# A change to a kernel

A Trainium2 kernel in Tile. Each change is traced through the code before it is run; then its result is given, and at the end why.

## The inputs

From the reference program:

~~~python
D_MODEL = 1024
BATCH = 1
SEQ = 1024
DEPTH = 1
N_MEM = 256
EPS = 1e-6
HEAD_DIM = 64
DIL_PATTERNS = ((128, 1), (512, 4), (2048, 16))
N_GROUPS = len(DIL_PATTERNS)
ATTN_SLOTS = 4
ATTN_HEADS = N_GROUPS * ATTN_SLOTS
ATTN_WIDTH = ATTN_HEADS * HEAD_DIM
ATTN_OUT = ATTN_SLOTS * HEAD_DIM
ROT_DIM = HEAD_DIM // 4
ROPE_THETA = 500000.0
CONV_WIDTH = 768
CONV_K = 3
MEM_HEADS = 4
MEM_HEAD_DIM = 128
MEM_WIDTH = MEM_HEADS * MEM_HEAD_DIM
N_BRANCH = 3
IN_SIZES = (ATTN_WIDTH, ATTN_WIDTH, ATTN_WIDTH, CONV_WIDTH, CONV_WIDTH, CONV_WIDTH,
            MEM_WIDTH, N_BRANCH * D_MODEL)
IN_COLS = sum(IN_SIZES)
IN_SPLITS = tuple(int(c) for c in np.cumsum(IN_SIZES)[:-1])
N_EXPERT_GROUPS = 4
EXPERTS_PER_GROUP = 8
N_EXPERTS = N_EXPERT_GROUPS * EXPERTS_PER_GROUP
TOP_K = 2
EXPERT_FF = 512
MOE_BLOCK = 256
kernel_name = 'hybrid_dilated_conv_mem_hmoe_block'
~~~

The reference program's inputs, by name, type and shape:

~~~text
x: float32 [1, 1024, 1024]
mem: float32 [1, 256, 1024]
positions: int32 [1, 1024]
g_mix: float32 [1, 1024]
g_mem: float32 [1, 1024]
w_in: float32 [1, 1024, 8192]
g_qn_attn: float32 [1, 64]
g_kn_attn: float32 [1, 64]
w_conv: float32 [1, 3, 768]
w_mem_kv: float32 [1, 1024, 1024]
g_qn_mem: float32 [1, 128]
g_kn_mem: float32 [1, 128]
w_proj_attn: float32 [1, 256, 1024]
w_proj_conv: float32 [1, 768, 1024]
w_proj_mem: float32 [1, 512, 1024]
w_out: float32 [1, 1024, 1024]
g_ffn: float32 [1, 1024]
w_router_group: float32 [1, 1024, 4]
b_router_group: float32 [1, 4]
w_router_expert: float32 [1, 1024, 32]
b_router_expert: float32 [1, 32]
w_gate: float32 [1, 32, 1024, 512]
w_up: float32 [1, 32, 1024, 512]
w_down: float32 [1, 32, 512, 1024]
~~~

## The kernel

This version passes the check below. Parts that the changes do not touch are left out, as marked.

~~~python
import math
from fractions import Fraction
from contextlib import ExitStack
import numpy as np
import concourse.bass as bass
import concourse.tile as tile
from concourse import mybir
from concourse.masks import make_identity
from concourse._compat import with_exitstack
F32 = mybir.dt.float32
F32R = mybir.dt.float32r
BF = mybir.dt.bfloat16
I32 = mybir.dt.int32
U32 = mybir.dt.uint32
AF = mybir.ActivationFunctionType
OP = mybir.AluOpType
# ... lines 17 to 19 left out
P = 128
S = 1024
D = 1024
NT = S // P
KT = D // P
# ... lines 25 to 27 left out
HD = 64
# ... lines 29 to 42 left out
class WStream:
# ... lines 44 to 48 left out
    def add(self, shape, loads):
        self.specs.append((shape, loads))
# ... lines 51 to 84 left out
    def done(self, i, k=1):
# ... lines 86 to 88 left out
        self.pump(k)
    def pump(self, k=1):
        while k > 0 and self.n_split < min(len(self.specs), self.n_done + self.hl_bufs):
            self._split()
            k -= 1
class Emit:
# ... lines 95 to 97 left out
    def later(self, n, fn, first=False):
        self.q.insert(0 if first else len(self.q), (self.t + n, fn))
    def _due(self, all_=False):
        while True:
            for k, (t, fn) in enumerate(self.q):
# ... lines 103 to 108 left out
    def unit(self, fn):
        fn()
        self.t += 1
        self._due()
# ... lines 113 to 117 left out
def tile_hybrid_block(ctx, tc, x, mem, positions, g_mix, g_mem, w_in, g_qn_attn, g_kn_attn,
                      w_conv, w_mem_kv, g_qn_mem, g_kn_mem, w_proj_attn, w_proj_conv,
# ... lines 120 to 124 left out
    mem = mem[0]
# ... lines 126 to 134 left out
    m8 = ctx.enter_context(tc.tile_pool(name="m8", bufs=2))
# ... lines 136 to 140 left out
    hbuf = dram.tile([S, D], F32, name="hbuf")
    kv_d = dram.tile([P, 2 * D], F32, name="kv_d")
    tab_d = [dram.tile([CAP * NE, 2], F32, name=f"tab_d{k}") for k in range(NTB)]
    E = Emit()
    def a8(name, dt=F32):
        return bigA.tile([P, 2, 1024], dt, name=name, tag="a8")
    def b8(name, dt=F32):
        return bigB.tile([P, 2, 1024], dt, name=name, tag="b8")
# ... lines 149 to 155 left out
        return small.tile(shape, dt, name=name, tag=name, **({"bufs": bufs} if bufs else {}))
    def bc_rows(ap, n):
        return bass.AP(tensor=ap.tensor, offset=ap.offset, ap=[[0, P], [1, n]])
    def rsqrt(ss, n, inv_d):
        a = st([P, n], f"rq_a{n}")
        nc.vector.tensor_scalar(a, ss, inv_d, EPS, op0=OP.mult, op1=OP.add)
        y = st([P, n], f"rq_y{n}")
        nc.vector.tensor_scalar(y.bitcast(I32), a.bitcast(I32), -0.5, float(0x5F3759DF),
                                op0=OP.mult, op1=OP.add)
        t = st([P, n], f"rq_t{n}")
        for _ in range(3):
            nc.vector.scalar_tensor_tensor(t, y, -0.5, y, op0=OP.mult, op1=OP.mult)
            nc.vector.tensor_tensor(t, t, a, OP.mult)
            nc.vector.scalar_tensor_tensor(y, t, 1.5, y, op0=OP.add, op1=OP.mult)
        return y
    def rsqrt_pool(ss, n, inv_d):
        a, y, t = (st([P, n], f"rp_{c}{n}", bufs=1) for c in "ayt")
        nc.gpsimd.tensor_scalar(a, ss, inv_d, EPS, op0=OP.mult, op1=OP.add)
        nc.gpsimd.tensor_scalar(y.bitcast(I32), a.bitcast(I32), -0.5, float(0x5F3759DF),
                                op0=OP.mult, op1=OP.add)
        for _ in range(3):
            nc.gpsimd.tensor_tensor(t, y, y, OP.mult)
            nc.gpsimd.tensor_tensor(t, t, a, OP.mult)
            nc.gpsimd.tensor_scalar(t, t, -0.5, 1.5, op0=OP.mult, op1=OP.add)
            nc.gpsimd.tensor_tensor(y, y, t, OP.mult)
        return y
# ... lines 182 to 185 left out
        nc.tensor.matmul(ps, lhsT=ll, rhs=rh, start=False, stop=last)
    def split(hi, lo, src, g=None):
        if g is None:
            nc.scalar.activation(hi, src, AF.Copy)
            nc.vector.tensor_tensor(lo, src, hi.bitcast(F32), OP.subtract)
        else:
            nc.scalar.activation(hi, src, AF.Copy, scale=g)
            nc.vector.scalar_tensor_tensor(lo, src, g, hi.bitcast(F32), op0=OP.mult, op1=OP.subtract)
# ... lines 194 to 201 stand in the diff
    ws = WStream(nc, wraw, whl, 5, 8)
    w_in_k = w_in.rearrange("(k p) c -> p k c", p=P)
    def blk(wk, k0, nk, c0, ncol):
        return ws.add([nk, ncol], [(0, nk * ncol, (nk, ncol), wk[:, k0:k0 + nk, c0:c0 + ncol])])
    W = {}
    def plan_qk(g):
        W["qk", g] = []
        for kt in range(KT):
            W["qk", g].append(ws.add([2, 256], [
                (0, 256, (256,), w_in_k[:, kt, C_Q + g * 256:C_Q + (g + 1) * 256]),
                (256, 512, (256,), w_in_k[:, kt, C_K + g * 256:C_K + (g + 1) * 256])]))
    def plan_proj(b, wp, nk):
        wpk = wp.rearrange("(k p) c -> p k c", p=P)
        W["proj", b] = []
        for cb in range(4):
            gch = [blk(w_in_k, 2 * c, 2, C_GATE + b * 1024 + cb * 256, 256) for c in range(4)]
            pch = [blk(wpk, 2 * c, 2, cb * 256, 256) for c in range(nk // 2)]
            W["proj", b].append((gch, pch))
    def plan_conv():
        W["conv"] = []
        for j in range(6):
            W["conv"].append([ws.add([3, 128], [
                (0, 384, (3, 128),
                 w_in_k[:, kt, C_CONV:C_CONV + 2304].rearrange("p (s c) -> p s c", s=3)
                 [:, :, j * 128:(j + 1) * 128])]) for kt in range(KT)])
    def plan_wide(key, wk, c0):
        W[key] = [blk(wk, kt, 1, c0, 512) for kt in range(KT)]
# ... lines 229 to 240 stand in the diff
                  for cb in range(4)]
    w_pa_k = w_proj_attn.rearrange("(k p) c -> p k c", p=P)
    W["proj0"] = [blk(w_pa_k, 0, 2, cb * 256, 256) for cb in range(4)]
    plan_conv()
    plan_proj(1, w_proj_conv, 6)
    plan_wide("qm", w_in_k, C_QM)
    plan_proj(2, w_proj_mem, 4)
    w_out_k = w_out.rearrange("(k p) c -> p k c", p=P)
    for h in range(2):
        plan_wide(("out", h), w_out_k, h * 512)
    MH = 128
    msc = MH ** -0.5
# ... lines 253 to 256 left out
    def head_norm(pool, ps, g_tile, bufs):
        sq = smb("sq")
        nc.scalar.activation(sq, ps, AF.Square)
        ss = st([P, 4], "ss4")
        nc.vector.tensor_reduce(ss, sq.rearrange("p (h d) -> p h d", d=MH), AX.X, OP.add)
        y = rsqrt(ss, 4, 1.0 / MH)
        qn = pool.tile([P, 4, MH], F32, name="mqn", tag="mqn", bufs=bufs)
        nc.vector.tensor_tensor(qn, ps.rearrange("p (h d) -> p h d", d=MH),
                                y[:, :, None].to_broadcast([P, 4, MH]), OP.mult)
        nc.gpsimd.tensor_tensor(qn, qn, g_tile[:, None, :].to_broadcast([P, 4, MH]), OP.mult)
# ... lines 267 to 286 stand in the diff
        square(ssx_[half], i, xrow[4 * half + i])
    def x_scale(half):
        y = rsqrt(ssx_[half], 4, 1.0 / D)
        for i in range(4):
            r = xrow[4 * half + i]
            if i % 2:
                nc.scalar.activation(r, r, AF.Copy, scale=y[:, i:i + 1])
            else:
                nc.vector.tensor_scalar(r, r, y[:, i:i + 1], None, op0=OP.mult)
    def x_piece(half, kt):
        o = slice(half * 512, (half + 1) * 512)
        p = trb() if kt % 2 else smb()
        for a in range(4):
            nc.tensor.transpose(p[:, a * P:(a + 1) * P], xrow[4 * half + a][:, kt * P:(kt + 1) * P],
                                ident)
        split(hT[kt][:, 0, o], hT[kt][:, 1, o], p, gT[:, 0, kt:kt + 1])
    csg = atc.tile([P, 2, 2, NT, 16], F32, name="csg")
    def rope_tables():
        pi_ = t0.tile([P, NT], I32, name="posi")
# ... lines 306 to 314 left out
        def parts(unit, bits, n):
            c, rem = [], unit
            for _ in range(n):
                q = Fraction(2) ** (math.floor(math.log2(float(rem))) - bits + 1)
                v = int(rem / q) * q
                c.append(float(v))
# ... lines 321 to 327 left out
        def turns(n, a, unit):
            nc.gpsimd.tensor_scalar(n, a, float(1 / unit), MAGIC, op0=OP.mult, op1=OP.add)
# ... lines 330 to 349 left out
        def sines():
# ... lines 351 to 357 left out
            for s in range(2):
                for c, v in ((0, n2), (1, n1)):
                    nc.gpsimd.tensor_tensor(
                        csg[:, s, c].rearrange("p t (a e) -> p t a e", a=2),
                        v[:, :, None, :].to_broadcast([P, NT, 2, 8]),
                        gqk[:, s, 0:ROT].rearrange("p (a e) -> p a e", a=2)[:, None]
                        .to_broadcast([P, NT, 2, 8]), OP.mult)
        return sines
    og = {}
    jp = atc.tile([P, 256], F32, name="jp")
    maskI = atc.tile([P, 256], F32, name="maskI")
    maskE = atc.tile([P, 128], F32, name="maskE")
    mask3 = atc.tile([P, 128], F32, name="mask3")
    gkm = atc.tile([P, 1], F32, name="gkm")
    wc = const.tile([P, 6, 3], F32, name="wc")
# ... lines 373 to 378 stand in the diff
            nc.gpsimd.dma_start(gcol[h * HD + ROT:(h + 1) * HD, s_:s_ + 1],
                                g_[0, ROT:HD].rearrange("(p c) -> p c", c=1))
# ... lines 381 to 388 stand in the diff
        nc.vector.tensor_scalar(maskE[64:128], jp[64:128, :128], 0.0, None, op0=OP.is_le)
        nc.gpsimd.iota(par, pattern=[[1, 128]], base=128, channel_multiplier=-1)
        nc.vector.tensor_scalar(par, par, 1, None, op0=OP.bitwise_and)
# ... lines 392 to 398 stand in the diff
    qT, kT, vv, statg = {}, {}, {}, {}
    def qk_chain(g, t, ps):
        dil = DILS[g]
        sq = smb("sq")
        nc.scalar.activation(sq, ps, AF.Square)
        ss = st([P, 8], "ss8")
        nc.vector.tensor_reduce(ss, sq.rearrange("p (h d) -> p h d", d=HD), AX.X, OP.add)
        y = rsqrt(ss, 8, 1.0 / HD)
        qn = atp.tile([P, 8, HD], F32, name="qn", tag="qn", bufs=3)
        nc.vector.tensor_tensor(qn, ps.rearrange("p (h d) -> p h d", d=HD),
                                y[:, :, None].to_broadcast([P, 8, HD]), OP.mult)
        rot = qn.rearrange("p (s h) d -> p s h d", s=2)[:, :, :, 0:ROT]
        rA = atp.tile([P, 2, 4, ROT], F32, name="rA", tag="rA", bufs=1)
        rB = atp.tile([P, 2, 4, ROT], F32, name="rB", tag="rB", bufs=1)
        for o_, c in ((rA, 0), (rB, 1)):
            nc.gpsimd.tensor_tensor(o_, rot, csg[:, :, c, t][:, :, None, :].to_broadcast([P, 2, 4, ROT]),
# ... lines 415 to 417 left out
        def tp():
# ... lines 419 to 421 left out
            qf = qn.rearrange("p h d -> p (h d)")
            for c in range(4):
                nc.tensor.transpose(p[:, c * P:(c + 1) * P], qf[:, c * P:(c + 1) * P], ident)
            n = P // dil
            L = S // dil
            for c, dst in ((0, qT[g]), (1, kT[g])):
                src = p[:, 2 * c * P:2 * (c + 1) * P].rearrange("p (a i r) -> p a r i", a=2, r=dil)
                d = dst.rearrange("p a (r i) -> p a r i", r=dil)[:, :, :, t * n:(t + 1) * n]
                if c == 0:
# ... lines 431 to 446 stand in the diff
                    mm3(ps, hcols(kt, slice(t * P, (t + 1) * P)), (w[:, 0], w[:, 1]),
                        kt == 0, kt == KT - 1)
                    if t == NT - 1:
                        ws.done(W["qk", g][kt], kt % 2)
                    if (g, t) == (0, 0) and kt + 4 < KT:
                        x_piece(0, kt + 4)
                        x_square(1, kt)
                        ws.pump()
                    if g == 0 and t in (2, 3) and kt % 2:
                        x_piece(1, 4 * (t - 2) + kt // 2)
# ... lines 457 to 463 stand in the diff
                ws.pump()
            return u
        return [unit(t) for t in range(NT)]
    def v_units(g, cuts=()):
        dil = DILS[g]
        vts = {}
        def turn(p, ct, T):
# ... lines 471 to 477 left out
        def keep(ct, hf, ps):
            if dil < 8:
                vts[ct, hf] = atp.tile([P, 512], F32, name="vT", tag="vT", bufs=3)
                nc.scalar.activation(vts[ct, hf], ps, AF.Copy)
                return
            for k in range(2):
                def f(k=k):
                    if hf == 0:
                        vts[ct, k] = atp.tile([P, 512], F32, name="vT", tag="vT", bufs=3)
# ... lines 487 to 492 left out
                if k:
                    E.later(0, f)
                else:
                    f()
        def tp(ct, q):
# ... lines 498 to 511 left out
        def unit(ct, hf):
            o = slice(hf * 512, (hf + 1) * 512)
            def gen():
                ps = bank()
                for kt in range(KT):
                    w = ws.get(W["v", g][kt // 2])
                    c = (kt % 2) * 256 + ct * P
                    mm3(ps, (w[:, 0, c:c + P], w[:, 1, c:c + P]), hcols(kt, o), kt == 0, kt == KT - 1)
                    if ct == 1 and hf == 1 and kt % 2:
                        ws.done(W["v", g][kt // 2], 0)
                    if kt in cuts:
                        yield
                keep(ct, hf, ps)
                if hf == 1:
                    for q in range(2):
                        E.later(2 * q + 2 if cuts else q + 1, tp(ct, q))
                ws.pump()
                yield
            g_ = gen()
            return [lambda: next(g_)] * (len(cuts) + 1)
        return [unit(ct, hf) for ct in range(2) for hf in range(2)]
    memT, mrs = [], []
    def mem_rows(kp):
        if kp == 0:
            memT.extend([b8("memT", F32R), b8("memT", F32R)])
        p = trb()
        for b_ in range(2):
            for a in range(2):
                kt = 2 * kp + b_
                nc.tensor.transpose(p[:, (2 * b_ + a) * P:(2 * b_ + a + 1) * P],
                                    xm[:, a, kt * P:(kt + 1) * P], ident)
        for b_ in range(2):
            kt = 2 * kp + b_
            v_ = memT[kt // 4].rearrange("p s (k m) -> p s k m", k=4)
            split(v_[:, 0, kt % 4], v_[:, 1, kt % 4], p[:, b_ * 256:(b_ + 1) * 256],
                  gT[:, 1, kt:kt + 1])
        if kp == 3:
# ... lines 549 to 556 stand in the diff
            for kt in range(KT):
                w = ws.get(W[key][kt])
                v_ = memT[kt // 4].rearrange("p s (k m) -> p s k m", k=4)
                c = slice(m_ * P, (m_ + 1) * P)
                mm3(ps, (v_[:, 0, kt % 4, c], v_[:, 1, kt % 4, c]), (w[:, 0], w[:, 1]),
                    kt == 0, kt == KT - 1)
                if m_ == 1:
                    ws.done(W[key][kt], kt % 2)
                if kt in cuts:
                    yield
            r = mrs[0][:, m_:m_ + 1]
            if key == "mv":
                stg = atp.tile([P, 512], F32, name="stg", tag="stg", bufs=1)
                nc.scalar.activation(stg, ps, AF.Copy, scale=r)
                nc.gpsimd.dma_start(kv_d[:, D + m_ * 512:D + (m_ + 1) * 512], stg)
            else:
                qn = atp.tile([P, 4, MH], F32, name="mkn", tag="qn", bufs=3)
                nc.scalar.activation(qn.rearrange("p h d -> p (h d)"), ps, AF.Copy, scale=r)
                sq = smb("sq")
# ... lines 576 to 584 stand in the diff
                    for h in range(4):
                        nc.tensor.transpose(p[:, h * P:(h + 1) * P], qn[:, h], ident)
                    nc.vector.tensor_scalar(stg, p, gkm[:, 0:1], None, op0=OP.mult)
# ... lines 588 to 603 stand in the diff
        for h in range(nh):
            c = slice(h * nk, (h + 1) * nk)
            nc.vector.tensor_tensor_reduce(out=pt[:, c], in0=ps[h], in1=mask, scale=1.0,
                                           scalar=-3e38, op0=OP.add, op1=OP.max,
                                           accum_out=sg[:, qt, 0, h0 + h:h0 + h + 1])
        nb = st([P, 4], "nb")
        nc.vector.tensor_scalar(nb[:, :nh], sg[:, qt, 0, h0:h0 + nh], -0.125, None, op0=OP.mult)
        for h in range(nh):
            c = slice(h * nk, (h + 1) * nk)
            nc.scalar.activation(pt[:, c], pt[:, c], AF.Exp, bias=nb[:, h:h + 1], scale=0.125,
                                 accum_out=sg[:, qt, 1, h0 + h:h0 + h + 1])
        return pt
    def pT_of(pt):
        p = trb()
        for c in range(4):
            nc.tensor.transpose(p[:, c * P:(c + 1) * P], pt[:, c * P:(c + 1) * P], ident)
        r = atp.tile([P, 512], F32, name="pTs", tag="pTs")
        nc.scalar.activation(r, p, AF.Copy)
        return r
    def att_units(g):
# ... lines 624 to 628 left out
        og[g] = b8(f"og{g}")
# ... lines 630 to 634 left out
        def interior(r, i0, kt0, qt, pr):
            t0_ = r * L + i0
            def u():
# ... lines 638 to 643 left out
                pt = softmax_unit(ps, 2, 256, maskI, qt, 2 * pr, g)
                def pv():
                    r_ = pT_of(pt)
                    def fin():
                        po = smb("po")
                        for h in range(2):
                            for kb in range(2):
                                c = (2 * h + kb) * P
                                nc.tensor.matmul(
                                    po[h * 64:(h + 1) * 64, :P],
                                    lhsT=v[:, kt0 + kb, (2 * pr + h) * 64:(2 * pr + h + 1) * 64],
# ... lines 655 to 661 stand in the diff
            base = r * L
            def u():
                ps = four()
                for h in range(4):
                    for s, (i0, kt_) in enumerate(((L - 64, kt_hi), (0, kt_lo))):
                        nc.tensor.matmul(ps[h][s * 64:(s + 1) * 64],
                                         lhsT=sel(q, h)[:, base + i0:base + i0 + 64],
                                         rhs=sel(k, h)[:, kt_ * P:(kt_ + 1) * P],
                                         start=True, stop=True)
                pt = softmax_unit(ps, 4, P, maskE, qt, 0, g)
                def pv():
                    r_ = pT_of(pt)
                    def fin():
                        po = smb("po")
                        for h in range(4):
                            for s, kt_ in enumerate((kt_hi, kt_lo)):
                                c = (h // 2) * P + s * 64
                                nc.tensor.matmul(
                                    po[(h % 2) * 64:(h % 2 + 1) * 64, c:c + 64],
                                    lhsT=v[:, kt_, h * 64:(h + 1) * 64],
                                    rhs=r_[:, h * P + s * 64:h * P + s * 64 + 64],
                                    start=True, stop=True)
                        pv_ = po[:, :256].rearrange("p (a c) -> p a c", a=2)
# ... lines 685 to 691 stand in the diff
            def u():
                ps = four()
                for h in range(4):
                    nc.tensor.matmul(ps[h],
                                     lhsT=sel(q, h)[:, T * P:(T + 1) * P],
                                     rhs=sel(k, h)[:, T * P:(T + 1) * P], start=True, stop=True)
                pt = softmax_unit(ps, 4, P, mask3, T, 0, g)
                def pv():
                    r_ = pT_of(pt)
                    def fin():
                        po = smb("po")
                        for h in range(4):
                            nc.tensor.matmul(
                                po[(h % 2) * 64:(h % 2 + 1) * 64, (h // 2) * P:(h // 2 + 1) * P],
                                lhsT=v[:, T, h * 64:(h + 1) * 64], rhs=r_[:, h * P:(h + 1) * P],
                                start=True, stop=True)
# ... lines 708 to 714 stand in the diff
            for s in range(7):
                for pr in range(2):
                    interior(0, 64 + 128 * s, s, s, pr)
            edge(0, 7, 0, 7)
        elif g == 1:
            for r in range(4):
                for pr in range(2):
                    interior(r, 64, 2 * r, r, pr)
# ... lines 723 to 742 left out
    def att_group(g, before, fillers, at):
        statg[g] = st([P, NT, 2, 4], "statg", bufs=2)
        for u in qk_units(g):
            E.unit(u)
        for u in before:
            E.unit(u)
        units = att_units(g)
        for i, u in enumerate(units):
            while at and at[0] == i:
                E.unit(fillers.pop(0))
                at.pop(0)
            E.unit(u)
        for u in fillers:
            E.unit(u)
        E.later(4, lambda: put_stats(g))
    oT = {}
    def group_weights(ftp):
# ... lines 760 to 769 left out
        mb = mx[:, :, None, :].to_broadcast([P, NT, 3, 4])
# ... lines 771 to 780 left out
    def combine(ftp, ee, sel, oT1):
# ... lines 782 to 788 left out
        for pr in range(2):
            oT[pr] = b8("oT0", F32R) if pr == 0 else oT1
            for hf in range(2):
# ... lines 792 to 802 left out
                E.later(1 + 2 * pr + hf, u)
    merged = []
    def gate_steps(chunks, jj, o, last, cuts=()):
        pg = bank()
        for kt in range(KT):
            w = ws.get(chunks[kt // 2])
            c = (kt % 2) * 256 + jj * P
            mm3(pg, (w[:, 0, c:c + P], w[:, 1, c:c + P]), hcols(kt, o), kt == 0, kt == KT - 1)
            if last and kt % 2:
                ws.done(chunks[kt // 2])
# ... lines 813 to 817 left out
    def proj_mm(chunks, nk, zT, jj, o, last):
        pp = bank()
        for kt in range(nk):
            w = ws.get(chunks[kt // 2])
# ... lines 822 to 824 left out
            if last and kt % 2:
                ws.done(chunks[kt // 2])
# ... lines 827 to 829 left out
    def gate0(cb, jj, hf, o, last, raw=False, cuts=()):
        g = gate_steps(W["gate0"][cb], jj, o, last, cuts)
        def step():
            next(g)
            ws.pump()
        def end():
            pg = next(g)
            if len(merged) <= cb:
                E.flush()
                merged.append(a8("merged"))
            m_ = merged[cb][:, jj, o]
            if raw:
                nc.scalar.activation(m_, pg, AF.Copy)
                E.later(40, lambda: nc.scalar.activation(m_, m_, AF.Sigmoid))
            else:
                nc.scalar.activation(m_, pg, AF.Sigmoid)
            ws.pump()
        return [step] * len(cuts) + [end]
    def proj0(cb, jj, hf, o, last):
        def u():
            pp = proj_mm([W["proj0"][cb]], 2, oT, jj, o, last)
            m_ = merged[cb][:, jj, o]
            nc.vector.tensor_tensor(m_, pp, m_, OP.mult)
            ws.pump()
        E.unit(u)
    def project(b, nk, zT, tp_, mid=None, gates={}):
        for cb in range(4):
            gch, pch = W["proj", b][cb]
            for jj, hf, o, last in halves:
                def u(jj=jj, hf=hf, o=o, last=last, cb=cb, gch=gch, pch=pch):
# ... lines 860 to 863 left out
                        mid()
                    pp = proj_mm(pch, nk, zT, jj, o, last)
                    m_ = merged[cb][:, jj, o]
                    nc.vector.tensor_tensor(sg, pp, sg, OP.mult)
                    nc.gpsimd.tensor_tensor(m_, m_, sg, OP.add)
                    ws.pump()
                E.unit(u)
# ... lines 871 to 885 stand in the diff
    for u in sum(g0[4:6], []):
        E.unit(u)
    at.close()
    with tc.tile_pool(name="oT1p", bufs=1) as o1p:
        oT1 = o1p.tile([P, 2, S], F32R, name="oT1")
        with tc.tile_pool(name="ftp", bufs=1) as ftp:
            ee, sel = group_weights(ftp)
            for u in sum(g0[6:10], []):
                E.unit(u)
            combine(ftp, ee, sel, oT1)
            for u in sum(g0[10:], []):
                E.unit(u)
            assert not E.q
        for g_ in gate_units:
            proj0(*g_)
    with tc.tile_pool(name="zp", bufs=1) as zp:
        zT = [b8(f"zT{j}", F32R) for j in range(4)]
        zT += [zp.tile([P, 2, S], F32R, name=f"zT{j}", tag=f"zT{j}") for j in range(4, 6)]
        with tc.tile_pool(name="cvp", bufs=1) as cv:
# ... lines 905 to 907 left out
            for j in range(6):
                cxs = {}
                def cpart(s, hf, j=j):
                    ps = bank()
                    o = slice(hf * 512, (hf + 1) * 512)
                    for kt in range(KT):
                        w = ws.get(W["conv"][j][kt])
# ... lines 915 to 917 left out
                        if s == 1 and hf == 1:
                            ws.done(W["conv"][j][kt])
# ... lines 920 to 935 left out
                    ws.pump(2)
                for s in (0, 2, 1):
                    for hf in range(2):
                        E.unit(lambda s=s, hf=hf: cpart(s, hf))
# ... lines 940 to 945 left out
    kvs = mp.tile([P, 2 * D], F32, name="kvs")
    nc.gpsimd.dma_start(kvs, kv_d)
    kmT = kvs[:, 0:D].rearrange("p (h m) -> p h m", h=4)
    vm = kvs[:, D:2 * D].rearrange("p (k c) -> p k c", k=2)
    gqm = mp.tile([P, MH], F32, name="gqm")
    nc.gpsimd.dma_start(gqm, bc_rows(g_qn_mem, MH))
    mpt = mps.enter_context(tc.tile_pool(name="mpt", bufs=2))
    omT = [b8(f"omT{h}", F32R) for h in range(4)]
    mq, mP = {}, {}
    CUTS = (1, 3, 4, 6)
    def mem_q(t):
        ps = bank()
        for kt in range(KT):
            w = ws.get(W["qm"][kt])
            mm3(ps, hcols(kt, slice(t * P, (t + 1) * P)), (w[:, 0], w[:, 1]), kt == 0, kt == KT - 1)
            if t == NT - 1:
                ws.done(W["qm"][kt])
# ... lines 963 to 966 left out
    def mem_qT(t):
        qn = mq.pop(t)
        p = trb()
        for h in range(4):
            nc.tensor.transpose(p[:, h * P:(h + 1) * P], qn[:, h], ident)
# ... lines 972 to 974 left out
    def mem_s(t, qm):
        sps, nbs = [], []
        for hp in range(2):
# ... lines 978 to 984 left out
            sps.append(ps)
            nbs.append(nb)
        def softmax():
            dns = []
            for hp in range(2):
                pt = mpt.tile([P, 512], F32, name="mpP", tag="mpP", bufs=4)
                dn = st([P, 2], "mdn")
                for h in range(2):
                    c = slice(h * 256, (h + 1) * 256)
                    nc.scalar.activation(pt[:, c], sps[hp][:, c], AF.Exp, bias=nbs[hp][:, h:h + 1],
                                         scale=msc, accum_out=dn[:, h:h + 1])
                mP[t, hp] = pt
                dns.append(dn)
            for hp in range(2):
                nc.vector.reciprocal(dns[hp], dns[hp])
                pv_ = mP[t, hp].rearrange("p (h m) -> p h m", h=2)
                nc.gpsimd.tensor_tensor(pv_, pv_, dns[hp][:, :, None].to_broadcast([P, 2, 256]),
                                        OP.mult)
        return softmax
    def mem_pT(t, hp):
        pt = mP.pop((t, hp))
        p = trb()
        for c in range(4):
            nc.tensor.transpose(p[:, c * P:(c + 1) * P], pt[:, c * P:(c + 1) * P], ident)
# ... lines 1009 to 1030 left out
    for t in range(NT + 3):
        def u(t=t):
# ... lines 1033 to 1048 left out
            if b >= 0:
                mem_pv(b, 0, r_)
                carry.append((b, 1, mem_pT(b, 1)))
# ... lines 1052 to 1055 left out
            ws.pump()
        E.unit(u)
    mem_pv(*carry.pop())
    mps.close()
    def msplit(t):
        m_ = m8.tile([P, 2, KT, P], F32R, name="mt", tag="m8")
        for cb in range(4):
            c = slice(2 * cb, 2 * cb + 2)
            split(m_[:, 0, c], m_[:, 1, c], merged[cb][:, :, t * P:(t + 1) * P])
        return m_
# ... lines 1066 to 1069 left out
    iob = post.tile([P, P], BF, name="iob")
    iot = post.tile([P, NE], F32, name="iot")
    tri = post.tile([P, P], BF, name="tri")
    ones = post.tile([P, P], BF, name="ones")
    pcol = post.tile([P, 1], F32, name="pcol")
    aux = post.tile([P, NT, 9], BF, name="aux")
    base = post.tile([P, 9], BF, name="base")
    prio = post.tile([P, 4], F32, name="prio")
    xe = [post.tile([P, D], F32, name=f"xe{i}") for i in range(2)]
    wts = post.tile([P, 2, NT], F32, name="wts")
    pos = post.tile([P, NT, NE], F32, name="pos")
    toti = post.tile([P, 1], I32, name="toti")
    nx = post.tile([P, NE], F32, name="nx")
    idx = post.tile([P, NR], I32, name="idx")
    lw = post.tile([P, NR], F32, name="lw")
    idx2 = post.tile([P, NE], I32, name="idx2")
    tab = post.tile([P, NTB, NE, 2], F32, name="tab")
    tsrc = post.tile([P, NT, 2, 2], F32, name="tsrc")
    tdst = post.tile([P, NT, 2], I32, name="tdst")
# ... lines 1089 to 1094 left out
    gffn = op_.tile([P, D], F32, name="gffn")
    def router_loads():
# ... lines 1097 to 1101 left out
        nc.gpsimd.dma_start(gffn, bc_rows(g_ffn, D))
    def router_consts():
        nc.gpsimd.tensor_tensor(wr, wr, gfT[:, :, None].to_broadcast([P, KT, 36]), OP.mult)
# ... lines 1105 to 1107 left out
        for t_ in xe:
            nc.gpsimd.memset(t_, 0.0)
# ... lines 1110 to 1117 left out
        nc.gpsimd.tensor_copy(aux[:, :, 0], pcol.to_broadcast([P, NT]))
# ... lines 1119 to 1122 left out
        for c in range(2):
            nc.gpsimd.tensor_scalar(tsrc[:, :, c, 0], iot[:, :NT], float(P), -FAR, op0=OP.mult,
                                    op1=OP.add)
            nc.gpsimd.tensor_tensor(tsrc[:, :, c, 0], tsrc[:, :, c, 0],
                                    pcol.to_broadcast([P, NT]), OP.add)
        nc.gpsimd.tensor_scalar(aux[:, :, 1], iot[:, :NT], -64.0, None, op0=OP.add)
        nc.gpsimd.tensor_scalar(prio, iot[:, 0:4], -1.0, 4.0, op0=OP.mult, op1=OP.add)
    E.later(4, router_loads)
    E.later(6, router_consts)
    project(2, 4, omT, pj, first_split, mgates)
    pjs.close()
    gu_v = [w.rearrange("e (p a) f -> e p (a f)", a=8) for w in (w_gate, w_up)]
    dn_v = w_down.rearrange("e (p a) d -> e p (a d)", a=4)
    class XStream:
# ... lines 1137 to 1143 left out
        def add(self, kind, src):
            self.specs.append((kind, src))
# ... lines 1146 to 1149 left out
        def load(self, queue=None):
            kind, src = self.specs[self.n_raw]
            pool, tag = (bigA, "a8")
            if kind == "gu":
                pool, tag = (r8, "r8") if self.count[kind] % 10 < 6 else (bigB, "b8")
            self.count[kind] += 1
            assert len(self.live[kind]) < self.room[kind]
            self.live[kind].append(self.n_raw)
# ... lines 1158 to 1232 left out
    class Routing:
        def __init__(self, pool):
            T = lambda name, sh, dt=F32: pool.tile(sh, dt, name=name)
# ... lines 1236 to 1238 left out
            self.M = T("Mh", [P, 2, NT, NE], BF)
# ... lines 1240 to 1242 left out
        def top2(self, a, b):
# ... lines 1244 to 1247 left out
            nc.vector.tensor_tensor(l_, l_, rsx[:, a:b, None].to_broadcast(bl), OP.mult)
            nc.vector.tensor_tensor(l_, l_, br[:, None, :].to_broadcast(bl), OP.add)
            nc.vector.tensor_reduce(gmx, l_[:, :, 0:4], AX.X, OP.max)
            nc.vector.tensor_tensor(oh, l_[:, :, 0:4], gmx[:, :, None].to_broadcast(b4), OP.is_ge)
            nc.vector.tensor_tensor(oh, oh, prio[:, None, :].to_broadcast(b4), OP.mult)
            gp = st([P, n], f"gp{n}", bufs=1)
            nc.vector.tensor_reduce(gp, oh, AX.X, OP.max)
            nc.vector.tensor_tensor(oh, oh, gp[:, :, None].to_broadcast(b4), OP.is_equal)
            nc.vector.tensor_scalar(oh, oh, -2.0 * NEG, NEG, op0=OP.mult, op1=OP.add)
            nc.vector.tensor_tensor(em, l_[:, :, 4:36].rearrange("p t (g e) -> p t g e", g=4),
                                    oh[:, :, :, None].to_broadcast(b48), OP.min)
# ... lines 1259 to 1265 left out
            for c in range(2):
                nc.vector.tensor_tensor(self.M[:, c, a:b], iot[:, None, :NE].to_broadcast([P, n, NE]),
                                        self.idf[:, a:b, c][:, :, None].to_broadcast([P, n, NE]),
                                        OP.is_equal)
            nc.vector.tensor_tensor(self.M[:, 0, a:b], self.M[:, 0, a:b], self.M[:, 1, a:b], OP.add)
        def ranks(self, meanwhile):
# ... lines 1272 to 1276 left out
            for i in range(NT - 1):
                nc.tensor.matmul(rk[:, i + 1:], lhsT=ones,
                                 rhs=M[:, 0, i][:, None, :].to_broadcast([P, NT - 1 - i, NE]),
# ... lines 1280 to 1283 left out
        def rest(self):
            T = lambda name, sh: st(sh, name, bufs=1)
# ... lines 1286 to 1290 left out
            nc.vector.tensor_tensor(gd, lg[:, :, 0:4], self.gmx[:, :, None].to_broadcast([P, NT, 4]),
# ... lines 1292 to 1318 left out
        def table_rows(self):
            T = lambda name, sh: st(sh, name, bufs=1)
            pm = moe.tile([P, D], F32, name="pm", tag="ye")[:, :NT * NE]
# ... lines 1322 to 1346 left out
    def slot_rows(pool, e, engs):
        RT[e] = []
        for i in range(NT):
            R = pool.tile([P, CAP], BF, name="R", tag="R", bufs=16)
            engs[i % len(engs)].tensor_scalar(R, iob[:, :CAP], pos[:, i, e:e + 1], None, op0=OP.is_equal)
            RT[e].append(R)
# ... lines 1353 to 1360 left out
    def slots(e, weights=True, rows=True):
# ... lines 1362 to 1364 left out
        for i, R in enumerate(RT.pop(e)):
# ... lines 1366 to 1388 left out
    x1 = [b8("x1") for _ in range(4)]
    for i in range(4):
        nc.sync.dma_start(x1[i], x[2 * i * P:2 * (i + 1) * P].rearrange("(a p) d -> p a d", p=P))
    def scale_rows(t, y):
# ... lines 1393 to 1396 left out
        else:
            h2 = op_.tile([P, D], F32, name="h2", tag="h2", bufs=2)
        nc.vector.scalar_tensor_tensor(h2, x1[t // 2][:, t % 2], y, gffn, op0=OP.mult, op1=OP.mult)
        nc.scalar.dma_start(hbuf[t * P:(t + 1) * P], h2)
    def tail(t, hf):
# ... lines 1402 to 1408 left out
        def norm(t0_, rsqrt=rsqrt, eng=nc.vector):
            n = t + 1 - t0_
            ss = st([P, n], f"ss{n}")
            eng.tensor_tensor(ss, ssx[:, t0_:t + 1, 0], ssx[:, t0_:t + 1, 1], OP.add)
            y = rsqrt(ss, n, 1.0 / D)
            eng.tensor_copy(rsx[:, t0_:t + 1], y)
            def scale():
                for i in range(n):
                    scale_rows(t0_ + i, y[:, i:i + 1])
            return scale
        def tp():
# ... lines 1420 to 1438 left out
        return norm, tp
    route = Routing(post)
    late = {}
    for hf in range(2):
        for t in range(NT):
            def u(t=t, hf=hf):
# ... lines 1445 to 1447 left out
                m_ = mts.pop((hf, t))
                ps = bank()
                for kt in range(KT):
                    w = ws.get(W["out", hf][kt])
                    mm3(ps, (m_[:, 0, kt], m_[:, 1, kt]), (w[:, 0], w[:, 1]),
                        kt == 0, kt == KT - 1)
                    if t == NT - 1:
                        ws.done(W["out", hf][kt])
                    if kt == 5 and "tp" in late:
                        late["lgt"] = late.pop("tp")()
# ... lines 1458 to 1468 left out
                norm, late["tp"] = tail(t, hf)
                if hf == 1 and t in (4, 6):
                    route.top2(*((0, 4) if t == 4 else (4, 6)))
                if hf == 1 and t == 6:
                    late["scale"] = norm(6, rsqrt_pool, nc.gpsimd)
                elif hf == 1 and t == 7:
                    late["norm"] = norm
                elif hf == 1 and t % 2:
                    late["scale"] = norm(t - 1)
                ws.pump()
# ... lines 1479 to 1481 left out
            E.unit(u)
    E.flush()
    ops.close()
    dense.close()
# ... lines 1486 to 1488 left out
    lgt = late["tp"]()
    late["norm"](7)()
# ... lines 1491 to 1506 left out
    def xeT(e):
        v = xe[e % 2][:CAP].rearrange("p (c a) -> p a c", a=KT)
        t = m8.tile([P, 2, KT, CAP], F32R, name="xT", tag="m8")
        for q in range(2):
# ... lines 1511 to 1513 left out
            pv = p.rearrange("p (a c) -> p a c", a=4)
            split(t[:, 0, 4 * q:4 * q + 4], t[:, 1, 4 * q:4 * q + 4], pv)
# ... lines 1516 to 1538 left out
    def actT_e(e):
# ... lines 1540 to 1545 left out
        pv = p.rearrange("p (a c) -> p a c", a=4)
        split(s_[:, 0], s_[:, 1], pv[:, 0:2])
        nc.scalar.activation(t, pv[:, 2:4], AF.Copy)
        AT[e] = t, s_
    def down_e(e):
# ... lines 1551 to 1553 left out
        for a, ch in enumerate(chs):
# ... lines 1555 to 1565 left out
        y = moe.tile([P, D], F32, name="ye", tag="ye")[:CAP]
# ... lines 1567 to 1607 left out
    c8s.close()
    def overflow():
        ov = ExitStack()
        op_ = ov.enter_context(tc.tile_pool(name="ovf", bufs=1))
        T = lambda name, sh, dt=F32: op_.tile(sh, dt, name=name)
# ... lines 1613 to 1615 left out
        for k_ in (1, 2, 4, 8, 16):
            nc.vector.tensor_copy(cu2, cum)
            nc.vector.tensor_tensor(cum[:, k_:], cu2[:, k_:], cu2[:, :NE - k_], OP.add)
# ... lines 1619 to 1625 left out
        with tc.For_i(0, n_ovf, 1):
# ... lines 1627 to 1639 left out
            nc.vector.tensor_tensor(pe_, pos, oh[:, None, :].to_broadcast([P, NT, NE]), OP.mult)
# ... lines 1641 to 1645 left out
            for i in range(NT):
                R = op_.tile([P, P], BF, name="o_R", tag="o_R", bufs=2)
# ... lines 1648 to 1655 left out
            gi = T("o_gi", [P, 1], I32)
# ... lines 1657 to 1660 left out
            wi = T("o_wi", [P, 2], I32)
# ... lines 1662 to 1688 left out
            for src in (g_r, u_r):
# ... lines 1690 to 1695 left out
                gu.append(ps)
# ... lines 1697 to 1712 left out
            y = T("o_y", [P, D])
# ... lines 1714 to 1721 left out
        ov.close()
    overflow()
_INS = ['x', 'mem', 'positions', 'g_mix', 'g_mem', 'w_in', 'g_qn_attn', 'g_kn_attn', 'w_conv',
        'w_mem_kv', 'g_qn_mem', 'g_kn_mem', 'w_proj_attn', 'w_proj_conv', 'w_proj_mem', 'w_out',
        'g_ffn', 'w_router_group', 'b_router_group', 'w_router_expert', 'b_router_expert',
        'w_gate', 'w_up', 'w_down']
_OUTS = [((1, S, D), 'float32')]
def kernel(**inputs):
# ... lines 1730 to 1734 left out
    for name in _INS:
        a = np.ascontiguousarray(inputs[name])
        arrays[f"in_{name}_dram"] = a
        args.append(nc.dram_tensor(f"in_{name}_dram", a.shape, mybir.dt.from_np(a.dtype),
                                   kind="ExternalInput").ap())
    for i, (shape, dtype) in enumerate(_OUTS):
        dt = mybir.dt.from_np(np.dtype(dtype))
        args.append(nc.dram_tensor(f"out_{i}_dram", shape, dt, kind="ExternalOutput").ap())
# ... lines 1743 to 1746 left out
~~~

## The check

Each version is built for the chip and then run in the instruction-level simulator with its race detector on. The run must end, and the outputs must be finite and agree with the reference within bounds. A version can fail by a data race, a semaphore race, a deadlock, NaN or inf, wrong values, a read of memory that it has not written, or a refusal by the build. The simulator fills memory that was never written with NaN and refuses most reads of bytes that still belong to an earlier tile. Tile gives a tile its slot at its first write; tiles of one tag take their slots in the order in which the code first writes them, while other ready work may be reordered; a deadlock over slots is found when the kernel is built.

## Change 1, to the kernel above

~~~diff
--- before.py
+++ after.py
@@ -194,8 +194,8 @@
     ident = const.tile([P, P], F32, name="ident")
     make_identity(nc, ident)
     gT = const.tile([P, 2, KT], F32, name="gT")
+    nc.scalar.dma_start(gT[:, 1], g_mem[0].rearrange("(k p) -> p k", p=P))
     nc.gpsimd.dma_start(gT[:, 0], g_mix[0].rearrange("(k p) -> p k", p=P))
-    nc.gpsimd.dma_start(gT[:, 1], g_mem[0].rearrange("(k p) -> p k", p=P))
     dense = ExitStack()
     wraw = dense.enter_context(tc.tile_pool(name="wrawp", bufs=5))
     whl = dense.enter_context(tc.tile_pool(name="whlp", bufs=8))
@@ -229,12 +229,12 @@
     w_kv_k = w_mem_kv.rearrange("(k p) c -> p k c", p=P)
     def plan_v(g):
         W["v", g] = [blk(w_in_k, 2 * c, 2, C_V + g * 256, 256) for c in range(4)]
+    plan_wide("mk", w_kv_k, 0)
     plan_qk(0)
     plan_v(0)
     plan_v(1)
     plan_qk(1)
     plan_v(2)
-    plan_wide("mk", w_kv_k, 0)
     plan_wide("mv", w_kv_k, 512)
     plan_qk(2)
     W["gate0"] = [[blk(w_in_k, 2 * c, 2, C_GATE + cb * 256, 256) for c in range(4)]
@@ -267,20 +267,21 @@
         return qn
     xt = [a8("xt") for _ in range(4)]
     xrow = [xt[i // 2][:, i % 2] for i in range(NT)]
-    for i in range(4):
-        nc.sync.dma_start(xrow[i], x[i * P:(i + 1) * P])
+    def x_load(a, b):
+        for i in range(a, b):
+            nc.sync.dma_start(xrow[i], x[i * P:(i + 1) * P])
+    xm = b8("xm")
+    for a_ in range(2):
+        nc.sync.dma_start(xm[:, a_], mem[a_ * P:(a_ + 1) * P])
     ws.start()
-    for i in range(4, NT):
-        nc.sync.dma_start(xrow[i], x[i * P:(i + 1) * P])
-    xm = b8("xm")
+    x_load(0, 2)
     at = ExitStack()
     atc = at.enter_context(tc.tile_pool(name="atc", bufs=1))
     atp = at.enter_context(tc.tile_pool(name="atp", bufs=2))
     t0s = ExitStack()
     t0 = t0s.enter_context(tc.tile_pool(name="t0", bufs=1))
-    stg0 = atp.tile([P, 512], F32, name="stg", tag="stg", bufs=1)
-    junk = stg0.bitcast(BF)
     def square(ss, i, r):
+        junk = atp.tile([P, 512], F32, name="junk", tag="pt", bufs=4).bitcast(BF)
         nc.scalar.activation(junk, r, AF.Square, accum_out=ss[:, i:i + 1])
     ssx_ = [st([P, 4], "ssr4", bufs=2) for _ in range(2)]
     def x_square(half, i):
@@ -373,6 +374,7 @@
     gqk = atc.tile([P, 2, ROT], F32, name="gqk")
     gcol = atc.tile([P, 2], F32, name="gcol")
     nc.gpsimd.memset(gcol, 1.0)
+    nc.gpsimd.dma_start(gkm, g_kn_mem[0].rearrange("(p c) -> p c", c=1))
     for s_, g_ in ((0, g_qn_attn), (1, g_kn_attn)):
         nc.gpsimd.dma_start(gqk[:, s_], bc_rows(g_, ROT))
         for h in range(2):
@@ -381,8 +383,9 @@
     def att_consts():
         nc.gpsimd.iota(jp, pattern=[[1, 256]], base=0, channel_multiplier=-1,
                        allow_small_or_imprecise_dtypes=True)
-        mtmp = stg0[:, :256]
-        par = stg0[:, 256:384].bitcast(I32)
+        tmp = atp.tile([P, 512], F32, name="stg", tag="stg", bufs=1)
+        mtmp = tmp[:, :256]
+        par = tmp[:, 256:384].bitcast(I32)
         nc.vector.tensor_scalar(mtmp, jp, 0.0, None, op0=OP.is_ge)
         nc.vector.scalar_tensor_tensor(maskI, jp, 128.0, mtmp, op0=OP.is_le, op1=OP.mult)
         nc.vector.tensor_scalar(maskE[0:64], jp[0:64, :128], 0.0, None, op0=OP.is_ge)
@@ -392,7 +395,6 @@
         nc.vector.tensor_scalar(mask3, par, 0.0, None, op0=OP.is_equal)
         for m_ in (maskI, maskE, mask3):
             nc.vector.tensor_scalar(m_, m_, -1.0, -NEG, op0=OP.add, op1=OP.mult)
-        nc.gpsimd.dma_start(gkm, g_kn_mem[0].rearrange("(p c) -> p c", c=1))
         for kk in range(3):
             nc.gpsimd.dma_start(wc[:, :, kk], w_conv[0, kk].rearrange("(j p) -> p j", p=P))
         nc.scalar.activation(st([P, 1], "nb1", bufs=1), ident[:, 0:1], AF.Exp)
@@ -431,16 +433,11 @@
                     nc.scalar.activation(d, src, AF.Copy, scale=gcol[:, 0:1])
                 else:
                     nc.vector.tensor_scalar(d, src, gcol[:, 1:2], None, op0=OP.mult)
-        lag = {NT - 2: 3, NT - 1: 4} if g == 0 else {t_: 4 for t_ in range(NT - 3, NT)}
+        lag = ({NT - 2: 3, NT - 1: 4}, {NT - 2: 4, NT - 1: 6}, {t_: 4 for t_ in range(NT - 3, NT)})[g]
         E.later(4 if t == 0 else lag.get(t, 3), tp)
     def qk_units(g):
         def unit(t):
             def u():
-                if (g, t) == (0, 0):
-                    ws.pump(2)
-                    for kt in range(4):
-                        x_piece(0, kt)
-                        ws.pump(kt > 0)
                 ps = bank()
                 for kt in range(KT):
                     w = ws.get(W["qk", g][kt])
@@ -457,7 +454,7 @@
                 if (g, t) == (0, 0):
                     x_scale(1)
                     sines()
-                    nc.sync.dma_start(xm, mem.rearrange("(a p) d -> p a d", p=P))
+                    t0s.close()
                 qk_chain(g, t, ps)
                 if (g, t) == (0, 4):
                     att_consts()
@@ -549,8 +546,7 @@
             ss = st([P, 2], "ssr2", bufs=1)
             for a in range(2):
                 square(ss, a, xm[:, a])
-            mrs.append(rsqrt_pool(ss, 2, 1.0 / D))
-            t0s.close()
+            mrs.append(rsqrt(ss, 2, 1.0 / D))
     def mem_kv(key, m_, cuts=()):
         def gen():
             ps = bank()
@@ -576,9 +572,8 @@
                 nc.scalar.activation(sq, qn.rearrange("p h d -> p (h d)"), AF.Square)
                 ss = st([P, 4], "ssm4")
                 nc.vector.tensor_reduce(ss, sq.rearrange("p (h d) -> p h d", d=MH), AX.X, OP.add)
-                y = rsqrt_pool(ss, 4, 1.0 / MH)
-                def norm():
-                    nc.vector.tensor_tensor(qn, qn, y[:, :, None].to_broadcast([P, 4, MH]), OP.mult)
+                y = rsqrt(ss, 4, 1.0 / MH)
+                nc.vector.tensor_tensor(qn, qn, y[:, :, None].to_broadcast([P, 4, MH]), OP.mult)
                 def tp():
                     stg = atp.tile([P, 512], F32, name="stg", tag="stg", bufs=1)
                     p = trb()
@@ -588,16 +583,13 @@
                     nc.gpsimd.dma_start(
                         kv_d[:, 0:D].rearrange("p (h m) -> p h m", h=4)[:, :, m_ * P:(m_ + 1) * P],
                         stg.rearrange("p (h m) -> p h m", h=4))
-                E.later(4, norm)
-                E.later(7, tp)
+                E.later(2, tp)
             ws.pump()
             yield
         g_ = gen()
         return [lambda: next(g_)] * (len(cuts) + 1)
     sines = rope_tables()
-    for i in range(4):
-        x_square(0, i)
-    x_scale(0)
+    TLAG = (4, 4, 4)
     def softmax_unit(ps, nh, nk, mask, qt, h0, g):
         pt = atp.tile([P, 512], F32, name="pt", tag="pt", bufs=4)
         sg = statg[g]
@@ -655,7 +647,7 @@
                                     rhs=r_[:, c:c + P], start=(kb == 0), stop=(kb == 1))
                         nc.vector.tensor_copy(ov[:, pr, r, i0:i0 + P], po[:, :P])
                     E.later(2, fin, True)
-                E.later(4, pv)
+                E.later(TLAG[g], pv)
                 ws.pump()
             units.append(u)
         def edge(r, kt_hi, kt_lo, qt):
@@ -685,7 +677,7 @@
                         nc.vector.tensor_copy(ov[:, :, r, L - 64:L], pv_[:, :, :64])
                         nc.vector.tensor_copy(ov[:, :, r, 0:64], pv_[:, :, 64:])
                     E.later(2, fin, True)
-                E.later(4, pv)
+                E.later(TLAG[g], pv)
                 ws.pump()
             units.append(u)
         def diag(T):
@@ -708,7 +700,7 @@
                         nc.vector.tensor_copy(ov[:, :, T, :],
                                               po[:, :256].rearrange("p (a i) -> p a i", a=2))
                     E.later(2, fin, True)
-                E.later(4, pv)
+                E.later(TLAG[g], pv)
                 ws.pump()
             units.append(u)
         if g == 0:
@@ -871,15 +863,32 @@
     gate_units = [(cb,) + h for cb in range(4) for h in halves]
     CUTS4 = (1, 3, 5)
     flat = lambda ls: [u for l_ in ls for u in l_]
-    f0 = flat(v_units(1, CUTS4))
-    at0 = list(range(15)) + [14]
-    for kp, i in enumerate((2, 5, 8, 11)):
-        k = at0.index(i) + 1
-        f0.insert(k, lambda kp=kp: mem_rows(kp))
-        at0.insert(k, i)
-    att_group(0, flat(v_units(0)), f0, at0)
-    f1 = flat([mem_kv(k_, m_, CUTS4) for k_ in ("mk", "mv") for m_ in range(2)])
-    att_group(1, flat(v_units(2)), f1, sorted(list(range(12)) + [1, 4, 7, 10]))
+    mk = [mem_kv("mk", m_, CUTS4) for m_ in range(2)]
+    mem_rows(0)
+    ws.pump(2)
+    mem_rows(1)
+    for i in range(4):
+        E.unit(mk[0][i])
+        if i < 2:
+            mem_rows(2 + i)
+    x_load(2, 4)
+    x_square(0, 0)
+    x_square(0, 1)
+    for i in range(4):
+        E.unit(mk[1][i])
+        if i == 0:
+            x_square(0, 2)
+            x_square(0, 3)
+            x_scale(0)
+        if i == 2:
+            x_load(4, NT)
+            for kt in range(2):
+                x_piece(0, kt)
+    for kt in range(2, 4):
+        x_piece(0, kt)
+    att_group(0, flat(v_units(0)), flat(v_units(1, CUTS4)), list(range(15)) + [14])
+    f1 = flat(v_units(2, CUTS4)) + flat([mem_kv("mv", m_, CUTS4) for m_ in range(2)])
+    att_group(1, f1[:8], f1[8:], sorted(list(range(12)) + [1, 4, 7, 10]))
     g0 = [gate0(*g_, raw=i < 4, cuts=((3,), (3,), (1, 3, 5), (1, 3, 5))[i] if i < 4 else ())
           for i, g_ in enumerate(gate_units)]
     att_group(2, g0[0] + g0[1], g0[2] + g0[3], list(range(8)))
~~~

### Trace

1. Hunks in order.
 - `gT[:, 1]` load moves to the scalar queue.
 - `plan_wide("mk", ...)` becomes the first weight plan.
 - `xm` is loaded first in two halves; x loads are cut into `x_load` pieces; `stg0` goes and `junk` becomes a tag "pt" tile per call.
 - The `gkm` load moves before `att_consts`, whose scratch becomes a new "stg" tile.
 - `lag` for g=1 becomes {6:4, 7:6}; the pumps and x_pieces at the head of unit (0,0), ahead of `bank()`, go; `t0s.close()` moves there.
 - `mem_rows` and the mk norm use `rsqrt`; `norm` is inline and `tp` is at lag 2.
 - `TLAG` is (4,4,4), the old constant.
 - The driver runs mk first; v2 is cut into pieces and f1 is split 8/16.

2. gT on scalar. Is the queue legal, and is the load ordered before use? Source and destination are DRAM and SBUF with one dtype and no cast; the Trainium skill's DMA page ties only cast and accumulate to GpSimd. The halves [:, 0] and [:, 1] are disjoint, and Tile waits on the DMA before `split(..., gT[:, 1, kt:kt + 1])`. Closed.

3. Weight order. Planned: mk(8), qk0(8), v0(4), v1(4), qk1(8), v2(4), mv(8), qk2, gate0. Consumed: mk before `att_group(0)`; then qk0, v0 as `before`, v1 as fillers; qk1, v2, mv; qk2, gate0. The orders agree.

4. Pumping with 8 hi/lo slots. `ws.pump(2)` gives n_split 2. Piece mk[0][0] takes kt 0,1. Piece mk[0][1] takes kt 2,3, with no printed pump between. Does `ws.get` split on demand? Its body is left out (lines 51 to 84), as is `start`, so this stays open. The cap is not in the way: n_done + 8 = 8 covers all mk chunks. In mk[1], `ws.done(W[key][kt], kt % 2)` pumps at kt 1,3,5,7 to 12, and the closing pump makes 13. So qk0 chunks 0..4 are split before unit (0,0). There kt 0..3 pump one each: 14, 15, 16, where 8+8 caps. Chunk 7 is ready before its read, so the removed pumps are not missed.

5. memT timing. Cuts (1,3,5) give four pieces. mem_rows(0), (1) come first and fill kt 0..3. mk[0][0] reads 0,1; mem_rows(2) fills 4,5; mk[0][1] reads 2,3; mem_rows(3) fills 6,7 and appends `mrs`. mk[0][2] reads 4,5; mk[0][3] reads 6,7 and then `mrs[0]`. Every write precedes its read.

6. Does `mrs[0]`, now in tag `rq_y2`, survive until mv ends? Other n=2 calls to `rsqrt` are in `norm(t - 1)` of the output phase, long after mv. The tag existed already through that call. `rq_y4` is used by mk, x_scale(0), x_scale(1) and, later, `head_norm`, each followed at once in the code by its readers. Closed.

7. mk tail. `y` and the multiply are both on Vector and Tile gives the wait. `tp` registered at t=3 is due at 5 and runs after mk[1][0]; that of mk[1], registered at t=7, is due at 9 and runs after unit (0,0). It reads `gkm`, whose DMA is emitted when the constants are set up, earlier. Tag "qn", 3 slots: mkn0, mkn1, qn(0,0); qn(0,1) takes the slot of mkn0, whose transposes were emitted long before, and qn(0,2) the slot of mkn1. Nothing circular arises.

8. Tag "stg", one slot: mk0, mk1, then `att_consts` at (0,4), then mv. mk1's write is emitted after (0,0), before (0,4). The GpSimd DMA out of stg waits on Vector for its data; `att_consts` waits on that DMA. In `att_consts`, `mtmp` is written by the is_ge op and `par` by iota, each before it is read. `junk` in tag "pt" is 512 fp32 = 1024 bf16, the width of a row, is never read, and shares 4 slots with tiles of the same shape.

9. x rows. x_load(0,2), then (2,4) before `x_square(0, 0)`; squares of rows 2,3 then `x_scale(0)` after mk[1][0]; x_load(4, NT) and pieces 0,1 after mk[1][2]; pieces 2,3 after the loop; pieces 4..7 in (0,0) ahead of their kt. Rows 4..7 are loaded before `x_square(1, kt)`. First writes of the "a8" tiles stay in the old order, as do xm, memT, memT, og0 in "b8".

10. t0. Are its tiles touched after (0,0)? The printed users are rope_tables and `sines()`, which runs one line earlier; later hidden users cannot be seen. `atc` and `atp` were opened before it, so the close order holds.

11. Group 1 lags. qk t=7 is registered at T and due at T+6, after five of the eight `before` pieces. The first attention unit follows all eight, so qT and kT are complete in emission order. t=6 with lag 4 is earlier. Groups 0 and 2 keep their maps.

12. v2 in pieces. f1 is 16 + 8 = 24: eight before, 16 fillers, and `at` has 12 + 4 = 16 entries. keep of (ct0,hf0) runs at piece 3, of (ct0,hf1) at piece 7. tp(0,0) is due after piece 8 and tp(0,1) after two or more further units, counting attention units, so no later than piece 10. The third and fourth vT tiles come at piece 11; with 3 slots the fourth takes that of (0,0), already read. Is `E.later(0, f)` for k=1 before its tp? It fires right after its unit, the tp at +2 or +4. All of vv[2] is emitted within the fillers or a few units later, before group 2's attention. Group 0's last pv and fin fall within six units, inside the eight qk units of group 1.

13. PSUM. An accumulation in `bank()` stays open across units, as v1 and mk pieces already did. The per-bank rule on the Trainium skill's PSUM page matters only if two groups shared one; separate live tiles do not share a bank, and Tile orders engines within one. Closed.

14. Weighing. No printed line shows a race, a missing write or a slot cycle. The riskiest new access is `ws.get` for mk chunk 2 ahead of any printed pump; its body is not printed, while the cap of 8 leaves room for a split on demand. Next is qn7's transpose at lag 6, closed by the eight `before` pieces. The forecast is a pass.

Verdict before the run: it passes the check (chance of passing: 75 in 100).

### Result

The version passed the check. It also gave the right result on a Trainium2 chip.

## Why change 1 passed

A near version read memory that it had not written, or went out of bounds:

~~~text
RuntimeError: Attempt to read data for sbuf tensor gkm_150 (id: 33) accessed memory that's uninitialized
~~~

From that version to this one:

~~~diff
--- before.py
+++ after.py
@@ -375,4 +375,5 @@
     gcol = atc.tile([P, 2], F32, name="gcol")
     nc.gpsimd.memset(gcol, 1.0)
+    nc.gpsimd.dma_start(gkm, g_kn_mem[0].rearrange("(p c) -> p c", c=1))
     for s_, g_ in ((0, g_qn_attn), (1, g_kn_attn)):
         nc.gpsimd.dma_start(gqk[:, s_], bc_rows(g_, ROT))
@@ -395,5 +396,4 @@
         for m_ in (maskI, maskE, mask3):
             nc.vector.tensor_scalar(m_, m_, -1.0, -NEG, op0=OP.add, op1=OP.mult)
-        nc.gpsimd.dma_start(gkm, g_kn_mem[0].rearrange("(p c) -> p c", c=1))
         for kk in range(3):
             nc.gpsimd.dma_start(wc[:, :, kk], w_conv[0, kk].rearrange("(j p) -> p j", p=P))
@@ -434,5 +434,5 @@
                 else:
                     nc.vector.tensor_scalar(d, src, gcol[:, 1:2], None, op0=OP.mult)
-        lag = {NT - 2: 3, NT - 1: 4} if g == 0 else {t_: 4 for t_ in range(NT - 3, NT)}
+        lag = ({NT - 2: 3, NT - 1: 4}, {NT - 2: 4, NT - 1: 6}, {t_: 4 for t_ in range(NT - 3, NT)})[g]
         E.later(4 if t == 0 else lag.get(t, 3), tp)
     def qk_units(g):
@@ -590,5 +590,5 @@
         return [lambda: next(g_)] * (len(cuts) + 1)
     sines = rope_tables()
-    TLAG = (4, 3, 4)
+    TLAG = (4, 4, 4)
     def softmax_unit(ps, nh, nk, mask, qt, h0, g):
         pt = atp.tile([P, 512], F32, name="pt", tag="pt", bufs=4)
@@ -888,6 +888,6 @@
         x_piece(0, kt)
     att_group(0, flat(v_units(0)), flat(v_units(1, CUTS4)), list(range(15)) + [14])
-    att_group(1, [], flat(v_units(2, CUTS4)) + flat([mem_kv("mv", m_, CUTS4) for m_ in range(2)]),
-              sorted(2 * list(range(12))))
+    f1 = flat(v_units(2, CUTS4)) + flat([mem_kv("mv", m_, CUTS4) for m_ in range(2)])
+    att_group(1, f1[:8], f1[8:], sorted(list(range(12)) + [1, 4, 7, 10]))
     g0 = [gate0(*g_, raw=i < 4, cuts=((3,), (3,), (1, 3, 5), (1, 3, 5))[i] if i < 4 else ())
           for i, g_ in enumerate(gate_units)]
~~~

The easiest place to break is the read of `gkm`. The change moves mk ahead of `att_group(0, ...)`. mk[0] ends at tick 3 and registers `E.later(2, tp)`, so its `tp` fires after mk[1][0]; mk[1]'s fires after unit (0,0). Both run `nc.vector.tensor_scalar(stg, p, gkm[:, 0:1], None, op0=OP.mult)`. `att_consts()` runs only in unit (0,4). In the version before the change, mk ran as a filler of group 1, after `att_consts`, so a load there came first.

This version issues `nc.gpsimd.dma_start(gkm, ...)` right after `nc.gpsimd.memset(gcol, 1.0)`, before any mk piece. Tile tracks that write and makes the Vector read wait on the DMA.

The near version kept the load in `att_consts`. Its message says `gkm` was read uninitialized. It names no instruction; the mk `tp` is the only printed reader, so it is likely the one. The deciding rule, from the code and the message: Tile orders a read after writes already issued in the code, and a later DMA cannot supply an earlier read. The other hunks were not run apart.

The trace in hindsight. The forecast was right. Step 7 decided it, in one line on `gkm`: its DMA is emitted at setup, earlier than both `tp` calls. It did not say that the old place in `att_consts` would come too late, and step 14 named `ws.get` as riskiest instead.

Step 9 is false: "as do xm, memT, memT, og0 in "b8"" stay in the old order. Before, `mem_rows(2)`, which first writes the second memT, ran at index 8, while the first `fin` was due about index 3; the old order was xm, memT, og0, memT (taking `ov` as a view of `og[g]`, a left-out line).

Steps 4 and 10 rested on left-out lines. The pass settles the doubts about `ws.get` without a pump and about `t0` for this simulator run.

To carry over. When a change moves a consumer earlier in a Tile kernel, list each constant it reads and check that the load is issued in code before the new position, counting `E.later` ticks for deferred readers.
